# A change to a kernel

A Trainium2 kernel in raw Bass. Each change is traced through the code before it is run; then its result is given, and at the end why.

## The inputs

From the reference program:

~~~python
D_MODEL = 2048
BATCH = 1
SEQ = 256
DEPTH = 2
D_MIX = D_MODEL
D_POOL = D_MIX // 2
POOL_WINDOWS = (2, 4, 8, 16)
N_POOL_GROUPS = len(POOL_WINDOWS)
POOL_C = D_POOL // N_POOL_GROUPS
N_HEADS = 8
NOPE_DIM = 128
ROPE_DIM = 64
V_DIM = 128
D_ATT = N_HEADS * V_DIM
Q_LORA = D_MODEL // 4
KV_LORA = D_MODEL // 4
ROPE_THETA = 10000.0
Q_BLOCK = 128
D_IN = D_POOL + Q_LORA + KV_LORA + ROPE_DIM
D_FF = 5632
CONV_W = 3
PLE_DIM = 256
EPS = 1e-6
kernel_name = 'hybrid_pool_mla_convffn_ple'
_drawn_inputs = setup_inputs
def setup_inputs(seed: int = 0) -> dict:
    key = jax.random.key(seed)
    ks = jax.random.split(key, 24)
    f32 = jnp.float32
    def nrm(k, shape, fan_in):
        return jax.random.normal(k, shape, f32) * (fan_in ** -0.5)
    def gain(k, shape):
        return 1.0 + 0.02 * jax.random.normal(k, shape, f32)
    return {
        'x': jax.random.normal(ks[0], (BATCH, SEQ, D_MODEL), f32),
        'p': jax.random.normal(ks[1], (DEPTH, BATCH, SEQ, PLE_DIM), f32),
        'positions': jnp.broadcast_to(jnp.arange(SEQ, dtype=jnp.int32), (BATCH, SEQ)),
        'norm_mix_g': gain(ks[2], (DEPTH, D_MODEL)),
        'w_in': nrm(ks[3], (DEPTH, D_MODEL, D_IN), D_MODEL),
        'pool_w': nrm(ks[4], (DEPTH, N_POOL_GROUPS, POOL_C, POOL_C), POOL_C),
        'pool_scale': gain(ks[5], (DEPTH, D_POOL)),
        'q_norm_g': gain(ks[6], (DEPTH, Q_LORA)),
        'w_uq': nrm(ks[7], (DEPTH, Q_LORA, N_HEADS * (NOPE_DIM + ROPE_DIM)), Q_LORA),
        'kv_norm_g': gain(ks[8], (DEPTH, KV_LORA)),
        'w_ukv': nrm(ks[9], (DEPTH, KV_LORA, N_HEADS * (NOPE_DIM + V_DIM)), KV_LORA),
        'w_out': nrm(ks[10], (DEPTH, D_MIX, D_MODEL), D_MIX),
        'norm_ffn_g': gain(ks[11], (DEPTH, D_MODEL)),
        'w_up': nrm(ks[12], (DEPTH, D_MODEL, 2 * D_FF), D_MODEL),
        'conv_w': nrm(ks[13], (DEPTH, CONV_W, D_FF), CONV_W),
        'conv_b': 0.01 * jax.random.normal(ks[14], (DEPTH, D_FF), f32),
        'w_down': nrm(ks[15], (DEPTH, D_FF, D_MODEL), D_FF),
        'norm_ple_g': gain(ks[16], (DEPTH, D_MODEL)),
        'w_ple': nrm(ks[17], (DEPTH, PLE_DIM, D_MODEL), PLE_DIM),
        'w_ple_gate': nrm(ks[18], (DEPTH, D_MODEL, D_MODEL), D_MODEL),
        'final_norm_g': gain(ks[19], (D_MODEL,)),
    }
def setup_inputs(seed=0):
    import zlib
    import numpy as np
    out = dict(_drawn_inputs(seed))
    spreads = {}
    factors = {'norm_mix_g': 3.844,
     'pool_scale': 3.944,
     'q_norm_g': 8.0,
     'kv_norm_g': 8.0,
     'norm_ffn_g': 3.499,
     'conv_b': 8.0,
     'norm_ple_g': 8.0,
     'final_norm_g': 2.917}
    for name, (base, spread) in spreads.items():
        noise = np.random.default_rng([zlib.crc32(name.encode()), seed]).standard_normal(out[name].shape)
        drawn = base * np.exp(spread * noise) if base else spread * noise
        out[name] = __import__('jax').numpy.asarray(drawn.astype(out[name].dtype))
    for name, factor in factors.items():
        out[name] = (out[name] * factor).astype(out[name].dtype)
    return out
~~~

## The kernel

This version passes the check below. Parts that the changes do not touch are left out, as marked.

~~~python
from contextlib import ExitStack
import numpy as np
import concourse.bass as bass
from concourse import mybir
P = 128
F32 = mybir.dt.float32
F32R = mybir.dt.float32r
I32 = mybir.dt.int32
ACT = mybir.ActivationFunctionType
ALU = mybir.AluOpType
POOL_WINDOWS = (2, 4, 8, 16)
HEADS, NOPE, ROPE, VDIM = 8, 128, 64, 128
# ... lines 13 to 17 left out
RAW_SLOTS = 4
HALF_SLOTS = 6
AHEAD = 4
POOL_SETUP = 44 + 4 * len(POOL_WINDOWS) + 4 * len(POOL_WINDOWS)
DVE_REDUCED = 18
# ... lines 23 to 28 stand in the diff
    units = d_ff // BLK
    kt = d_model // P
    per_block = kt // 4
    c, chunk = 0, {}
    for name, n in (("cq", per_block), ("ckr", 6), ("pool", 2 * per_block), ("uq", 3),
                    ("ukv", 4), ("poolw", 1), ("out", n_blk * per_block), ("ffn", units * 3 * per_block),
                    ("ple", n_blk * per_block + 2)):
        chunk[name] = c
# ... lines 37 to 48 stand in the diff
    for name, n in (("cq", 1), ("pool", 2)):
        for i in range(n):
            last[block[name] + i] = 2 * (chunk[name] + (i + 1) * per_block) - 1
    last[block["ckv"]] = 2 * chunk["ckr"] + 5
    last[block["kr"]] = 2 * chunk["ckr"] + 11
    last[block["qrope"]] = 2 * chunk["uq"] + 1
    last[block["qnope"] + 1] = 2 * chunk["uq"] + 5
    last[block["knope"] + 1] = 2 * chunk["ukv"] + 3
# ... lines 57 to 63 stand in the diff
    for i in range(n_blk):
        last[block["ple"] - n_blk + i] = 2 * (chunk["ple"] - n_blk + i) + 1
    return dict(last=last, n_blk=n_blk, units=units, kt=kt, chunk=chunk, chunks=c, block=block, blocks=b, job=job, jobs=j)
def head_jobs(first):
# ... lines 68 to 79 left out
def build(nc, x, p, positions, norm_mix_g, w_in, pool_w, pool_scale, q_norm_g, w_uq, kv_norm_g, w_ukv,
          w_out, norm_ffn_g, w_up, conv_w, conv_b, w_down, norm_ple_g, w_ple, w_ple_gate, final_norm_g, out):
    L, D, _ = w_in.shape
    S = x.shape[1]
# ... lines 84 to 87 left out
    TT = S // P
    plan = layer_plan(D, D_FF)
    N_BLK, UNITS, KT = plan["n_blk"], plan["units"], plan["kt"]
    CH, BL, JB = plan["chunk"], plan["block"], plan["job"]
    CHUNKS, BLOCKS, JOBS = plan["chunks"], plan["blocks"], plan["jobs"]
    LKT = LORA // P
    PKT = D_POOL // P
    UNIT_CHUNKS = 3 * (KT // 4)
    UNIT_HALVES = 2 * UNIT_CHUNKS
    SCALE = float(NOPE + ROPE) ** -0.5
    LW = (LORA + ROPE) // 2
    KVR = LORA - LW
# ... lines 100 to 108 stand in the diff
    TAP = [POOL_S + PKT + t * FKT for t in range(3)]
    BIAS = TAP[2] + FKT
# ... lines 111 to 114 left out
    with ExitStack() as ctx:
        def sb(name, shape, dt=F32, scope=ctx):
            return scope.enter_context(nc.sbuf_tensor(name, shape, dt))
        def sem(name):
            return ctx.enter_context(nc.semaphore(name))
# ... lines 120 to 122 left out
        rstd = {n: rstds[:, i, :] for i, n in enumerate(("mix", "q", "kv", "ffn", "ple", "final"))}
        band_lo = sb("band_lo", [P, len(POOL_WINDOWS), 16], F32R)
# ... lines 125 to 131 stand in the diff
        mask = sb("mask", [P, 2 * P])
        band_hi = sb("band_hi", [P, len(POOL_WINDOWS), 3 * P], F32R)
        krt = (sb("krt_hi", [P, 2, S], F32R), sb("krt_lo", [P, 2, S], F32R))
# ... lines 135 to 156 left out
        with ExitStack() as scope:
# ... lines 158 to 168 left out
            qrt = (sb("qrt_hi", [P, HEADS // 2, S], F32R, scope=scope),
                   sb("qrt_lo", [P, HEADS // 2, S], F32R, scope=scope))
            with ExitStack() as early:
                up_ = (sb("upool_hi", [P, TT, BLK], F32R, scope=early),
                       sb("upool_lo", [P, TT, BLK], F32R, scope=early))
# ... lines 174 to 183 stand in the diff
            sq_h = sb("sq_h", [P, TT, BLK], mybir.dt.bfloat16, scope=scope)
        with ExitStack() as scope:
            pw = sb("pw", [P, 2, TT, 2 * BLK], scope=scope)
            sg = sb("sg", [P, 2, TT, BLK], scope=scope)
        with ExitStack() as scope:
            fin_g = sb("fin_g", [P, D], scope=scope)
        acc = [ctx.enter_context(nc.psum_tensor(f"acc{i}", [P, 2, BLK], F32)) for i in range(2)]
        tps = ctx.enter_context(nc.psum_tensor("tps", [P, T_BANKS, BLK], F32))
# ... lines 192 to 197 left out
        w_used = sem("w_used")
        pair_ready = sem("pair_ready")
        acc_free = [sem(f"acc_free{i}") for i in range(2)]
        t_ready = sem("t_ready")
        t_done = sem("t_done")
# ... lines 203 to 219 left out
        rstd_done = sem("rstd_done")
# ... lines 221 to 230 left out
        qk_hi = sem("qk_hi")
# ... lines 232 to 234 left out
        e_done = sem("e_done")
        p_rec = sem("p_rec")
# ... lines 237 to 242 stand in the diff
        tanh_done = sem("tanh_done")
        g_done = sem("g_done")
# ... lines 245 to 254 left out
        DIFF = 2 * LKT
# ... lines 256 to 263 left out
            n = LATE[i % len(LATE)] // 2 * LW if 0 <= i < 2 * len(LATE) else HALF
            return (m % 2) * n, n
# ... lines 266 to 271 stand in the diff
            cols = slice(j * BLK, (j + 1) * BLK)
            eng.dma_start(h[:, :, cols], x.rearrange("o (t p) n -> p (o t) n", p=P)[:, :, cols]).then_inc(
# ... lines 274 to 276 left out
        def _(sp):
            def load(l, c, pieces):
                slot = c % RAW_SLOTS
                sp.wait_ge(lo_done, 2 * CHUNKS * l + 2 * c + 2)
                sp.sem_inc(slot_seen, 1)
                src, width, shape = pieces
                dst = raw[:, slot, 0:width]
                if shape is not None:
                    dst = dst.rearrange("p (a b) -> p a b", b=shape)
                sp.dma_start(dst, src).then_inc(raw_landed[slot], 16)
# ... lines 287 to 381 left out
        def _(pool):
# ... lines 383 to 436 left out
            def factor(done, src, dst, n_terms, step0, halved=False):
# ... lines 438 to 454 left out
                ins.then_inc(rstd_done, 1)
            STEPS = 4 + 2 + 2 + 4 + 5
            p_v = p.rearrange("l o (t p) n -> l p (o t) n", p=P)
            pool.sem_inc(rstd_done, 1)
            with pool.Fori(0, L) as l:
# ... lines 460 to 462 left out
                factor(5 * l + 1, sumsq_lat[:, 0, :], rstd["q"], C_LORA, STEPS * l + 4)
                pool.wait_ge(sq_lat_done, 2 * TT * l + 2 * TT)
# ... lines 465 to 471 stand in the diff
                pool.tensor_tensor(xa[1][:, 0:4, :], conv[:, :, :], xa[0][:, 0:4, :].bitcast(F32),
                                   ALU.subtract).then_inc(g_lo, 1)
# ... lines 474 to 476 left out
            pool.dma_start(fin_g[:, :], final_norm_g.rearrange("(o n) -> o n", o=1).broadcast_to([P, D])).then_inc(
# ... lines 478 to 480 left out
            pool.wait_ge(lo_done, 2 * CHUNKS * L + 2 * RAW_SLOTS)
            for t in range(TT):
                pool.tensor_tensor(h_g[:, t, :], h[:, t, 0:2 * BLK], fin_g[:, 0:2 * BLK], ALU.mult).then_inc(
                    fin_gained, 1)
            pool.wait_ge(rstd_done, 5 * L + 1)
# ... lines 486 to 503 left out
        def _(act):
# ... lines 505 to 513 left out
            def split(l, m):
                c = m // 2
                if m % (2 * CHUNKS) == 0:
                    act.wait_ge(first_landed, l * 16 + (m // (2 * CHUNKS) * 16 + 16))
# ... lines 518 to 520 left out
                act.wait_ge(w_used, l * (2 * CHUNKS) + m + 1)
                at, n = span(m)
                copy(w_hi[:, half_of(m), 0:n], raw[:, c % RAW_SLOTS, at:at + n], ACT.Copy).then_inc(hi_done, 1)
            def steps(l, a, b):
                for m in range(a, b):
# ... lines 526 to 532 stand in the diff
                ins.then_inc(done, 1)
            def mix_job(l, i):
                gained(l, JB["mix"] + i, xa, 2 * i, G_MIX + 2 * i, hT_hi)
# ... lines 536 to 545 left out
            copy(sin[:, :, :], red[:, 0], ACT.Sin).then_inc(act_setup, 1)
            copy(cos[:, :, :], red[:, 1], ACT.Sin).then_inc(act_setup, 1)
# ... lines 548 to 559 left out
            def whole(l, b, bank, dst, done):
                copy(dst, acc[b % 2][:, bank, :], ACT.Copy).then_inc(done, 1)
            with act.Fori(0, L) as l:
# ... lines 563 to 579 left out
                def latent(i):
# ... lines 581 to 587 left out
                    else:
                        for t in range(TT):
                            copy(kr_in[:, t, :], acc[b % 2][:, t, KVR:LW], ACT.Copy,
                                 scale=rstd["mix"][:, t:t + 1]).then_inc(kr_out, 1)
                        for t in range(TT):
                            copy(lat[:, i, t, LW:LORA], acc[b % 2][:, t, 0:KVR], ACT.Copy,
                                 scale=rstd["mix"][:, t:t + 1]).then_inc(acc_free[b % 2], 1)
                    for t in range(TT):
                        act.wait_ge(acc_free[b % 2], BLOCKS * l + 2 * (b // 2 + 1) + t + 1)
# ... lines 597 to 607 left out
                for t in range(TT):
                    copy(lat[:, 1, t, 0:LW], acc[b % 2][:, t, 0:LW], ACT.Copy,
                         scale=rstd["mix"][:, t:t + 1]).then_inc(acc_free[b % 2], 1)
# ... lines 611 to 617 stand in the diff
                for i in range(2):
                    gained(l, JB["ckv"] + i, xb, LAT_KV + 2 * i, G_KV + 2 * i, lat_hi)
                steps(l, 26, 28)
                def pooled(i):
                    b = BL["pool"] + i
                    block_ready(act, l, b)
                    for t in range(TT):
                        copy(up_[0][:, t, :], acc[b % 2][:, t, :], ACT.Copy,
                             scale=rstd["mix"][:, t:t + 1]).then_inc(upool_hi, 1)
# ... lines 627 to 633 stand in the diff
                pooled(0)
# ... lines 635 to 639 left out
                def qk(b, kt, number=None):
                    if number is None:
                        block_ready(act, l, b)
# ... lines 643 to 649 stand in the diff
                diffs(1)
                steps(l, 42, 44)
                qk(BL["knope"], K_T, 2)
                qk(BL["knope"] + 1, K_T + 4)
# ... lines 654 to 660 stand in the diff
                for i in range(2):
# ... lines 662 to 669 left out
                def pool_rows(n):
                    b = BL["poolw"] + n
                    block_ready(act, l, b)
                    for k in range(4):
                        kt = 4 * n + k
                        copy(xb[0][:, kt, :], acc[b % 2][:, k // 2, (k % 2) * S:(k % 2 + 1) * S], ACT.Copy,
                             scale=scalar_of(POOL_S + kt)).then_inc(ypool_hi, 1)
                for i in range(HEADS + 2):
                    if i == 0:
                        pool_rows(0)
# ... lines 680 to 689 stand in the diff
                        copy(prob[:, i % 2, 0:P], prob[:, i % 2, 0:P], ACT.Exp, bias=nmx[:, i % 2, 0:1],
                             scale=SCALE, accum_out=psums[:, i % 2, 0:1])
                        copy(prob[:, i % 2, P:3 * P], prob[:, i % 2, P:3 * P], ACT.Exp, bias=nmx[:, i % 2, 1:2],
                             scale=SCALE, accum_out=psums[:, i % 2, 1:2]).then_inc(e_done, 1)
# ... lines 694 to 715 left out
                def split_u(l, v, m):
# ... lines 717 to 720 left out
                    act.wait_ge(w_used, l * (2 * CHUNKS) + v * UNIT_HALVES + (m + 1))
                    copy(w_hi[:, half_of(m), :], raw[:, c % RAW_SLOTS, (m % 2) * HALF:(m % 2 + 1) * HALF],
                         ACT.Copy).then_inc(hi_done, 1)
                def unit(l, u, v, with_down):
                    m0 = 2 * CH["ffn"] + (16 if with_down else 0)
                    b0 = BL["ffn"] + (2 if with_down else 0)
# ... lines 727 to 755 stand in the diff
                act.wait_ge(g_done, UNITS * l + UNITS)
                copy(xa[0][:, 0:4, :], conv[:, :, :], ACT.Copy).then_inc(g_hi, 1)
                d0 = 2 * (CHUNKS - plan["n_blk"] * 4 - 2 - N_BLK)
                def ple_job(j):
# ... lines 760 to 766 stand in the diff
                e0 = d0 + 2 * N_BLK
                def pw_out(i):
                    for k in range(2):
# ... lines 770 to 774 left out
                        for t in range(TT):
                            copy(pw[:, i, t, k * BLK:(k + 1) * BLK], acc[b % 2][:, t, :], ACT.Copy).then_inc(
# ... lines 777 to 823 left out
        def _(dve):
# ... lines 825 to 870 left out
            def lo(dst, src, hi, gain=None):
                if gain is None:
                    return dve.tensor_tensor(dst, src, hi.bitcast(F32), ALU.subtract)
                return dve.scalar_tensor_tensor(dst, src, gain, hi.bitcast(F32), ALU.mult, ALU.subtract)
# ... lines 875 to 917 left out
            with dve.Fori(0, L) as l:
# ... lines 919 to 981 left out
                for t in range(TT):
# ... lines 983 to 989 left out
                    dve.tensor_tensor(tmp[0], q2, st, ALU.mult).then_inc(qr_step, 1)
                    dve.tensor_tensor(o2, q2, ct, ALU.mult)
                    dve.tensor_tensor(tmp[1], q1, st, ALU.mult).then_inc(acc_free[b % 2], 1)
                    dve.wait_ge(qr_step, 3 * TT * l + 3 * t + 1)
                    dve.tensor_tensor(o1, o1, tmp[0], ALU.subtract).then_inc(qr_step, 1)
                    dve.wait_ge(acc_free[b % 2], BLOCKS * l + 2 * (b // 2 + 1) + t + 1)
                    dve.tensor_tensor(o2, o2, tmp[1], ALU.add).then_inc(qr_step, 1)
                    dve.wait_ge(qr_step, 3 * TT * l + 3 * t + 3)
                steps(l, 38, 40)
                def qk(b, kt, number):
# ... lines 1000 to 1006 stand in the diff
                diffs(1)
# ... lines 1008 to 1011 left out
                for i in range(2):
                    job = JB["qrope"] + i
                    dve.wait_ge(qr_hi, 2 * l + i + 1)
                    two = lambda x: x[:, 2 * i:2 * i + 2, :].rearrange("p a b -> p (a b)")
                    lo(two(qrt[1]), tps[:, job % T_BANKS, :], two(qrt[0])).then_inc(t_done, 1)
                steps(l, 46, 48)
                for i in range(2):
                    b = BL["v"] + i
                    for t in range(TT):
                        dve.wait_ge(v_hi, 4 * l + 2 * i + t + 1)
                        lo(v[1][:, t, i * BLK:(i + 1) * BLK], acc[b % 2][:, t, :],
                           v[0][:, t, i * BLK:(i + 1) * BLK]).then_inc(acc_free[b % 2], 1)
                steps(l, 48, 50)
                def pool_rows(n):
                    b = BL["poolw"] + n
                    for i in range(4):
                        kt = 4 * n + i
                        if i % 2 == 0:
                            dve.wait_ge(ypool_hi, PKT * l + kt + 2)
                        ins = lo(xb[1][:, kt, :], acc[b % 2][:, i // 2, (i % 2) * S:(i % 2 + 1) * S],
                                 xb[0][:, kt, :], scalar_of(POOL_S + kt))
                        if i % 2:
                            ins.then_inc(acc_free[b % 2], 1)
                for i in range(HEADS + 2):
# ... lines 1036 to 1042 stand in the diff
                        dve.tensor_tensor_reduce(prob[:, k, P:3 * P], bank[:, P:3 * P], mask[:, :], 1.0, MASKED,
                                                 ALU.add, ALU.max, mx[:, k, 1:2]).then_inc(t_done, 1)
                        dve.wait_ge(t_done, JOBS * l + JS[i] + 1 + T_BANKS)
                        dve.tensor_scalar(nmx[:, k, :], mx[:, k, :], -SCALE, None, ALU.mult).then_inc(s_ready, 1)
# ... lines 1047 to 1050 left out
                    if i >= 2:
                        dve.wait_ge(y_hi, HEADS * l + i - 1)
                        lo(xb[1][:, PKT + i - 2, :], tps[:, JY[i - 2] % T_BANKS, 0:S],
                           xb[0][:, PKT + i - 2, :]).then_inc(t_done, 1)
                    if 1 <= i <= HEADS:
                        dve.wait_ge(pt_hi, HEADS * l + i)
                        lo(pt[1][:, :], tps[:, JT[i - 1] % T_BANKS, 0:3 * P], pt[0][:, :]).then_inc(t_done, 1)
# ... lines 1058 to 1069 left out
                def add_block(l, b, j, v, finished):
                    block_ready(dve, l, b, v)
                    for t in range(TT):
                        hb = h[:, t, j * BLK:(j + 1) * BLK]
                        dve.tensor_tensor(hb, acc[b % 2][:, t, :], hb, ALU.add).then_inc(acc_free[b % 2], 1)
                    if finished:
                        dve.wait_ge(acc_free[b % 2], BLOCKS * l + 2 * (b // 2 + 2))
                        dve.sem_inc(h_ready, 1)
# ... lines 1078 to 1093 left out
                add_block(l, BL["out"] + 3, 3, None, True)
                steps(l, 84, 86)
                out_job(3)
# ... lines 1097 to 1160 stand in the diff
                with dve.Fori(1, UNITS) as u:
                    unit(l, u, u - 1, True)
                d0 = 2 * (CHUNKS - 4 * N_BLK - 2 - N_BLK)
                e0 = d0 + 2 * N_BLK
                bd = BL["ple"] - N_BLK
                def ple_job(j):
                    for i in (2 * j, 2 * j + 1):
                        gained(l, JB["ple_norm"] + i, xb, 2 * i, G_PLE + 2 * i, hT_hi, 3 * HJ * l + 2 * HJ + i + 1)
# ... lines 1169 to 1175 stand in the diff
                    steps(l, d0 + 2 + 2 * j, d0 + 3 + 2 * j)
                    ple_job(j)
                    steps(l, d0 + 3 + 2 * j, d0 + 4 + 2 * j)
                def gate(j):
                    b = BL["ple"] + 2 + j + 2 * (j // 2)
                    if j < N_BLK - 1:
                        dve.wait_ge(acc_free[b % 2], BLOCKS * l + 2 * (b // 2 + 2))
                    if j % 2 == 0:
                        bp = BL["ple"] + 4 * (j // 2) + 1
                        dve.wait_ge(acc_free[bp % 2], BLOCKS * l + 2 * (bp // 2 + 2))
# ... lines 1186 to 1190 left out
                    def added(t):
                        hb = h[:, t, j * BLK:(j + 1) * BLK]
# ... lines 1193 to 1230 left out
        def _(pe):
# ... lines 1232 to 1239 left out
            def three(dst, a_hi, a_lo, b_hi, b_lo, first, last):
                pe.matmul(dst, a_hi, b_hi, start=first, stop=False)
                pe.matmul(dst, a_lo, b_hi, start=False, stop=False)
                return pe.matmul(dst, a_hi, b_lo, start=False, stop=last)
            def halves(l, m, v=None):
                base = l * (2 * CHUNKS) + (2 * RAW_SLOTS + m + 1) if v is None else \
                    l * (2 * CHUNKS) + v * UNIT_HALVES + (2 * RAW_SLOTS + m + 1)
                pe.wait_ge(lo_done, base)
                return w_hi[:, half_of(m), :], w_lo[:, half_of(m), :]
            def free_acc(l, b, v=None):
# ... lines 1250 to 1256 stand in the diff
                    free_acc(l, b, v)
                for k in range(2):
                    cols = slice(k * BLK, (k + 1) * BLK)
                    for t in range(TT):
                        tok = slice(t * P, (t + 1) * P)
                        ins = three(acc[b % 2][:, t, :], x[0][:, kt + k, tok], x[1][:, kt + k, tok], hi[:, cols],
                                    lo[:, cols], first and k == 0, last and k == 1)
                ins.then_inc(w_used, 1)
            def square_halves(l, m, b, x, a, z, v=None):
# ... lines 1266 to 1272 stand in the diff
            def block_split(l, b, v=None):
# ... lines 1274 to 1280 stand in the diff
                    for i in range(2):
                        ins = pe.transpose(bank[:, i * S + t * P:i * S + (t + 1) * P], tiles(t, i), ident[:, :])
                ins.then_inc(t_ready, 1)
# ... lines 1284 to 1295 left out
            with pe.Fori(0, L) as l:
# ... lines 1297 to 1497 left out
                square_halves(l, m_out, b_out + 3, xb, 0, 2)
                pe.wait_ge(h_ready, 3 * N_BLK * l + N_BLK + 3)
# ... lines 1500 to 1548 stand in the diff
                    unit(u, u - 1, True)
                m, b = 2 * (CH["ple"] - N_BLK), BL["ple"] - N_BLK
                pe.wait_ge(g_lo, UNITS * l + UNITS)
# ... lines 1552 to 1560 left out
                def last_rows(m, b):
                    for t in range(TT):
                        tok = slice(t * P, (t + 1) * P)
                        for i in range(5, KT // 2):
                            hi, lo = halves(l, m + i)
                            for k in range(2):
                                cols = slice(k * BLK, (k + 1) * BLK)
# ... lines 1568 to 1628 left out
~~~

## The check

Each version is built for the chip and then run in the instruction-level simulator with its race detector on. The run must end, and the outputs must be finite and agree with the reference within bounds. A version can fail by a data race, a semaphore race, a deadlock, NaN or inf, wrong values, a read of memory that it has not written, or a refusal by the build. The simulator fills memory that was never written with NaN and refuses most reads of bytes that still belong to an earlier tile.

## Change 1, to the kernel above

~~~diff
--- before.py
+++ after.py
@@ -23,6 +23,10 @@
 BLK = 512
 LATE = (6, 6, 4)
 T_BANKS = 4
+ACC_UNIT = 4
+JOB_UNIT = 8
+ROWS_JOBS = 5
+P_JOBS = 4
 WARM = 20
 def layer_plan(d_model, d_ff):
     n_blk = d_model // BLK
@@ -37,12 +41,14 @@
         c += n
     b, block = 0, {}
     for name, n in (("cq", 1), ("ckv", 1), ("kr", 1), ("pool", 2), ("qrope", 1), ("qnope", 2), ("knope", 2),
-                    ("v", 2), ("poolw", 2), ("out", n_blk), ("ffn", units * (2 + n_blk)), ("ple", 2 * n_blk)):
+                    ("v", 2), ("poolw", 2), ("out", n_blk), ("ffn", 2 + ACC_UNIT * (units - 1) + n_blk),
+                    ("ple", 2 * n_blk)):
         block[name] = b
         b += n
     j, job = 0, {}
     for name, n in (("mix", kt // 2), ("cq", 2), ("kr", 1), ("ckv", 2), ("diff", 4), ("qrope", 2),
-                    ("heads", 3 * HEADS), ("ffn_norm", kt // 2), ("ffn", 4 * units), ("p", 1), ("ple_norm", kt // 2)):
+                    ("heads", 3 * HEADS), ("ffn_norm", kt // 2), ("rows", ROWS_JOBS), ("ffn", 4 + JOB_UNIT * (units - 1)),
+                    ("p", P_JOBS), ("ple_norm", kt // 2)):
         job[name] = j
         j += n
     last = {}
@@ -57,7 +63,7 @@
     last[block["v"] + 1] = 2 * chunk["ukv"] + 7
     for i in range(2):
         last[block["poolw"] + i] = 2 * chunk["poolw"] + i
-    for name, ends in (("out", (11, 15, 23, 31)), ("ffn", (7, 15, 23, 31, 33, 35, 37, 39)),
+    for name, ends in (("out", (11, 15, 23, 31)), ("ffn", (7, 7, 23, 23, 33, 35)),
                        ("ple", (1, 1, 9, 17, 19, 19, 27, 35))):
         for i, m in enumerate(ends):
             last[block[name] + i] = 2 * chunk[name] + m
@@ -100,9 +106,17 @@
     assert 3 * LW <= HALF and sum(LATE) == KT
     assert TT == 2 and LORA == BLK and D_POOL == 2 * BLK and PLE == 2 * P and LKT == 4
     assert CHUNKS % RAW_SLOTS == 0 and 2 * CHUNKS % HALF_SLOTS == 0 and UNIT_CHUNKS % RAW_SLOTS == 0
-    assert BLOCKS % 2 == 0 and JOBS % T_BANKS == 0
+    assert BLOCKS % 2 == 0 and JOBS % T_BANKS == 0 and JB["ffn"] % T_BANKS == 0 and BL["ffn"] % 2 == 0
     JS, JT, JY = head_jobs(JB["heads"])
     LAST = plan["last"]
+    FFN_JOBS = JB["p"] - JB["ffn"]
+    TURNS = JOBS - (ROWS_JOBS - 1) - FFN_JOBS - (P_JOBS - 1)
+    def turned(l, job):
+        n = job
+        for name, skipped in (("rows", ROWS_JOBS - 1), ("ffn", FFN_JOBS), ("p", P_JOBS - 1)):
+            if job > JB[name]:
+                n -= skipped
+        return TURNS * l + (n + 1)
     G_MIX, G_FFN, G_PLE = 0, KT, 2 * KT
     POOL_S = 3 * KT
     FKT = D_FF // P
@@ -125,7 +139,8 @@
         raw = sb("raw", [P, RAW_SLOTS, CHUNK])
         w_hi = sb("w_hi", [P, HALF_SLOTS, HALF], F32R)
         w_lo = sb("w_lo", [P, HALF_SLOTS, HALF], F32R)
-        xa = (sb("xa_hi", [P, KT, S], F32R), sb("xa_lo", [P, KT, S], F32R))
+        x_both = sb("xa", [P, KT, 2, S], F32R)
+        xa = (x_both[:, :, 0, :], x_both[:, :, 1, :])
         xb = (sb("xb_hi", [P, KT, S], F32R), sb("xb_lo", [P, KT, S], F32R))
         h = sb("h", [P, TT, D])
         ident = sb("ident", [P, P])
@@ -174,10 +189,11 @@
             prob = sb("prob", [P, 2, 3 * P], scope=scope)
             pt = (sb("pt_hi", [P, 3 * P], F32R, scope=scope), sb("pt_lo", [P, 3 * P], F32R, scope=scope))
         with ExitStack() as scope:
-            gate_tok = sb("gate_tok", [P, TT, BLK], scope=scope)
-            up_tok = sb("up_tok", [P, TT, BLK], scope=scope)
+            gate_f = sb("gate_f", [P, 4, S], scope=scope)
+            up_f = sb("up_f", [P, 4, S], scope=scope)
             conv = sb("conv", [P, 4, S], scope=scope)
-            sig = sb("sig", [P, 4, S], scope=scope)
+            rstd_row = sb("rstd_row", [P, S], scope=scope)
+            sb("below_p", [P, 3, S], scope=scope)
             gt = (sb("gt_hi", [P, 4, S], F32R, scope=scope), sb("gt_lo", [P, 4, S], F32R, scope=scope))
             p_tok = sb("p_tok", [P, TT, PLE], scope=scope)
             ppt = (sb("ppt_hi", [P, 2, S], F32R, scope=scope), sb("ppt_lo", [P, 2, S], F32R, scope=scope))
@@ -237,6 +253,12 @@
         p_norm = sem("p_norm")
         pt_hi = sem("pt_hi")
         y_hi = sem("y_hi")
+        rows_wide = sem("rows_wide")
+        rows_done = sem("rows_done")
+        gate_step = sem("gate_step")
+        up_done = sem("up_done")
+        gate_lo = sem("gate_lo")
+        up_lo = sem("up_lo")
         conv_step = sem("conv_step")
         silu_done = sem("silu_done")
         conv_done = sem("conv_done")
@@ -266,6 +288,9 @@
         def block_ready(eng, l, b, v=None):
             base = l * (2 * CHUNKS) if v is None else l * (2 * CHUNKS) + v * UNIT_HALVES
             eng.wait_ge(w_used, base + (HALF_SLOTS + LAST[b] + 1))
+        def halves_used(eng, l, m, v=None):
+            base = l * (2 * CHUNKS) if v is None else l * (2 * CHUNKS) + v * UNIT_HALVES
+            eng.wait_ge(w_used, base + (HALF_SLOTS + m + 1))
         def scalar_of(col):
             return prm[:, col:col + 1]
         def load_x(eng, j):
@@ -465,7 +490,7 @@
                 factor(5 * l + 2, sumsq_lat[:, 1, :], rstd["kv"], C_LORA, STEPS * l + 6)
                 pool.wait_ge(sq_done, TT * (3 * N_BLK * l + SQ + N_BLK + 2))
                 factor(5 * l + 3, sumsq[:, :, :], rstd["ffn"], C_D, STEPS * l + 8)
-                pool.wait_ge(t_ready, JOBS * l + JB["ffn"] + 1)
+                block_ready(pool, l, BL["ffn"])
                 pool.dma_start(p_tok[:, :, :], p_v[bass.ds(l, 1)].rearrange("l p t n -> p (l t) n")).then_inc(
                     p_landed, 16)
                 pool.wait_ge(g_hi, UNITS * l + UNITS)
@@ -526,7 +551,7 @@
                     split(l, m + AHEAD)
             act.sem_inc(sq_done, TT)
             def gained(l, job, dst, kt, gain, done):
-                act.wait_ge(t_ready, JOBS * l + job + 1)
+                act.wait_ge(t_ready, turned(l, job))
                 for i in range(2):
                     ins = copy(dst[0][:, kt + i, :], tps[:, job % T_BANKS, i * S:(i + 1) * S], ACT.Copy,
                                scale=scalar_of(gain + i))
@@ -611,7 +636,7 @@
                 steps(l, 14, 20)
                 latent(1)
                 steps(l, 20, 26)
-                act.wait_ge(t_ready, JOBS * l + JB["kr"] + 1)
+                act.wait_ge(t_ready, turned(l, JB["kr"]))
                 bank = tps[:, JB["kr"] % T_BANKS, 0:S]
                 copy(krt[0][0:ROPE, 0, :], bank[0:ROPE], ACT.Copy)
                 copy(krt[0][ROPE:P, 1, :], bank[ROPE:P], ACT.Copy).then_inc(kr_hi, 1)
@@ -627,7 +652,7 @@
                 def diffs(i):
                     for k in range(2):
                         job = JB["diff"] + 2 * i + k
-                        act.wait_ge(t_ready, JOBS * l + job + 1)
+                        act.wait_ge(t_ready, turned(l, job))
                         kt = DIFF + 4 * i + 2 * k
                         copy(xb[0][:, kt:kt + 2, :].rearrange("p a b -> p (a b)"), tps[:, job % T_BANKS, :],
                              ACT.Copy).then_inc(diff_hi, 1)
@@ -643,7 +668,8 @@
                     else:
                         act.wait_ge(pair_ready, 5 * l + number)
                     for k in range(2):
-                        whole(l, b, k, xa[0][:, kt + 2 * k:kt + 2 * k + 2, :].rearrange("p a b -> p (a b)"), qk_hi)
+                        copy(xa[0][:, kt + 2 * k:kt + 2 * k + 2, :], acc[b % 2][:, k, :].rearrange(
+                            "p (a b) -> p a b", b=S), ACT.Copy).then_inc(qk_hi, 1)
                 qk(BL["qnope"], Q_T, 1)
                 qk(BL["qnope"] + 1, Q_T + 4)
                 steps(l, 40, 42)
@@ -654,7 +680,7 @@
                 steps(l, 44, 46)
                 for i in range(2):
                     job = JB["qrope"] + i
-                    act.wait_ge(t_ready, JOBS * l + job + 1)
+                    act.wait_ge(t_ready, turned(l, job))
                     copy(qrt[0][:, 2 * i:2 * i + 2, :].rearrange("p a b -> p (a b)"), tps[:, job % T_BANKS, :],
                          ACT.Copy).then_inc(qr_hi, 1)
                 steps(l, 46, 48)
@@ -680,10 +706,10 @@
                     if i == HEADS + 1:
                         steps(l, 49 + i, 50 + i)
                     if i >= 2:
-                        act.wait_ge(t_ready, JOBS * l + JY[i - 2] + 1)
+                        act.wait_ge(t_ready, turned(l, JY[i - 2]))
                         copy(xb[0][:, PKT + i - 2, :], tps[:, JY[i - 2] % T_BANKS, 0:S], ACT.Copy).then_inc(y_hi, 1)
                     if 1 <= i <= HEADS:
-                        act.wait_ge(t_ready, JOBS * l + JT[i - 1] + 1)
+                        act.wait_ge(t_ready, turned(l, JT[i - 1]))
                         copy(pt[0][:, :], tps[:, JT[i - 1] % T_BANKS, 0:3 * P], ACT.Copy).then_inc(pt_hi, 1)
                     if i < HEADS:
                         act.wait_ge(s_ready, HEADS * l + i + 1)
@@ -727,29 +753,24 @@
                     def go(a, b):
                         for m in range(a, b):
                             split_u(l, v, m0 + m + AHEAD)
-                    def at_block(k):
-                        block_ready(act, l, b0 + k, v)
-                    def rows_out(k, dst):
-                        at_block(k)
-                        for t in range(TT):
-                            copy(dst[:, t, :], acc[(b0 + k) % 2][:, t, :], ACT.Copy,
-                                 scale=rstd["ffn"][:, t:t + 1]).then_inc(acc_free[(b0 + k) % 2], 1)
                     if with_down:
                         go(0, 2)
-                        at_block(-1)
+                        halves_used(act, l, m0 - 1, v)
                         act.wait_ge(g_done, UNITS * l + u)
                         copy(gt[0][:, :, :], conv[:, :, :], ACT.Copy).then_inc(g_hi, 1)
-                    go(2, 8)
-                    if not with_down:
-                        act.wait_ge(rstd_done, 5 * l + 5)
-                    rows_out(0, gate_tok)
-                    go(8, 13)
+                    go(2, 9)
+                    for k in range(2):
+                        block_ready(act, l, b0 + k, v)
+                        copy(gate_f[:, 2 * k:2 * k + 2, :], acc[k][:, :, S:2 * S], ACT.Copy).then_inc(gate_lo, 1)
+                    go(9, 13)
                     act.wait_ge(conv_done, UNITS * l + u + 1)
-                    copy(sig[:, :, :], conv[:, :, :], ACT.Tanh, scale=0.5).then_inc(tanh_done, 1)
-                    go(13, 16)
-                    rows_out(1, up_tok)
+                    copy(gate_f[:, :, :], conv[:, :, :], ACT.Tanh, scale=0.5).then_inc(tanh_done, 1)
+                    go(13, 17 if with_down else 16)
+                    halves_used(act, l, m0 + 15, v)
+                    act.wait_ge(g_done, UNITS * l + u)
+                    copy(up_f[:, :, :], tps[:, :, S:2 * S], ACT.Copy).then_inc(up_lo, 1)
                     if with_down:
-                        go(16, 24)
+                        go(17, 24)
                 unit(l, 0, 0, False)
                 with act.Fori(1, UNITS) as u:
                     unit(l, u, u - 1, True)
@@ -760,7 +781,7 @@
                     for i in (2 * j, 2 * j + 1):
                         norm_job(JB["ple_norm"], i, xb, G_PLE)
                 steps(l, d0, d0 + 1)
-                act.wait_ge(t_ready, JOBS * l + JB["p"] + 1)
+                act.wait_ge(t_ready, turned(l, JB["p"]))
                 copy(ppt[0][:, :, :].rearrange("p a b -> p (a b)"), tps[:, JB["p"] % T_BANKS, :], ACT.Copy).then_inc(
                     p_hi, 1)
                 steps(l, d0 + 1, d0 + 3)
@@ -1000,7 +1021,9 @@
                     for k in range(2):
                         dve.wait_ge(qk_hi, 8 * l + number + k + 1)
                         two = lambda x: x[:, kt + 2 * k:kt + 2 * k + 2, :].rearrange("p a b -> p (a b)")
-                        lo(two(xa[1]), acc[b % 2][:, k, :], two(xa[0])).then_inc(acc_free[b % 2], 1)
+                        lo(xa[1][:, kt + 2 * k:kt + 2 * k + 2, :], acc[b % 2][:, k, :].rearrange(
+                            "p (a b) -> p a b", b=S), xa[0][:, kt + 2 * k:kt + 2 * k + 2, :]).then_inc(
+                                acc_free[b % 2], 1)
                 qk(BL["qnope"], Q_T, 0)
                 qk(BL["qnope"] + 1, Q_T + 4, 2)
                 steps(l, 40, 42)
@@ -1036,7 +1059,7 @@
                     k = i % 2
                     if i < HEADS:
                         bank = tps[:, JS[i] % T_BANKS]
-                        dve.wait_ge(t_ready, JOBS * l + JS[i] + 1)
+                        dve.wait_ge(t_ready, turned(l, JS[i]))
                         dve.sem_inc(scores_seen, 1)
                         dve.tensor_tensor_reduce(prob[:, k, 0:P], bank[:, 0:P], mask[:, P:2 * P], 1.0, MASKED,
                                                  ALU.add, ALU.max, mx[:, k, 0:1])
@@ -1097,64 +1120,96 @@
                 def unit(l, u, vv, with_down):
                     m0 = 2 * CH["ffn"] + (16 if with_down else 0)
                     b0 = BL["ffn"] + (2 if with_down else 0)
-                    j0 = JB["ffn"] + (4 if with_down else 0)
                     c0 = 8 * UNITS * l + 8 * u
                     def go(a, b):
                         for m in range(a, b):
                             split(l, m0 + m + AHEAD, vv)
-                    def job_ready(k):
-                        dve.wait_ge(t_ready, JOBS * l + 4 * vv + (j0 + k + 1))
                     def tap(t, ft):
                         return prm[:, bass.ds(4 * u + (TAP[t] + ft), 1)]
-                    def gate_t(ft):
-                        return tps[:, (j0 + ft // 2) % T_BANKS, (ft % 2) * S:(ft % 2 + 1) * S]
+                    def rows_spread():
+                        dve.wait_ge(rstd_done, 5 * l + 5)
+                        for t in range(TT):
+                            ins = dve.tensor_scalar(up_f[:, t, 0:P], ident[:, :], 0.0, rstd["ffn"][:, t:t + 1],
+                                                    ALU.mult, ALU.add)
+                        ins.then_inc(rows_wide, 1)
+                    def rows_kept():
+                        dve.wait_ge(t_ready, turned(l, JB["rows"]))
+                        dve.tensor_copy(rstd_row[:, :], tps[:, JB["rows"] % T_BANKS, 0:S]).then_inc(t_done, ROWS_JOBS)
+                        dve.wait_ge(t_done, JOBS * l + (JB["ffn"] + T_BANKS))
+                        dve.sem_inc(rows_done, 1)
+                    def by_row(x):
+                        return x, rstd_row[:, :].unsqueeze(1).broadcast_to([P, 4, S])
                     if with_down:
                         go(0, 2)
                         dve.wait_ge(g_hi, UNITS * l + u)
                         lo(gt[1][:, :, :], conv[:, :, :], gt[0][:, :, :]).then_inc(g_lo, 1)
-                    go(2, 11)
+                        go(2, 9)
+                    else:
+                        go(2, 4)
+                        rows_spread()
+                        go(4, 8)
+                        rows_kept()
+                        go(8, 9)
+                        dve.wait_ge(rows_done, l + 1)
+                    for k in range(2):
+                        dve.wait_ge(gate_lo, 2 * UNITS * l + 2 * u + (k + 1))
+                        dve.tensor_tensor(gate_f[:, 2 * k:2 * k + 2, :], acc[k][:, :, 0:S], gate_f[:, 2 * k:2 * k + 2, :],
+                                          ALU.add).then_inc(gate_step, 1)
+                        dve.wait_ge(gate_step, 3 * UNITS * l + 3 * u + (k + 1))
+                        dve.sem_inc(acc_free[k], 2)
+                    go(9, 10)
+                    dve.tensor_tensor(gate_f[:, :, :], *by_row(gate_f[:, :, :]), ALU.mult).then_inc(gate_step, 1)
+                    go(10, 11)
+                    dve.wait_ge(gate_step, 3 * UNITS * l + 3 * u + 3)
                     for ft in range(4):
-                        if ft % 2 == 0:
-                            job_ready(ft // 2)
-                        dve.tensor_scalar(conv[:, ft, :], gate_t(ft), tap(2, ft),
+                        dve.tensor_scalar(conv[:, ft, :], gate_f[:, ft, :], tap(2, ft),
                                           prm[:, bass.ds(4 * u + (BIAS + ft), 1)], ALU.mult,
                                           ALU.add).then_inc(conv_step, 1)
+                    go(11, 12)
                     for ft in range(4):
                         dve.wait_ge(conv_step, c0 + (ft + 1))
-                        dve.scalar_tensor_tensor(conv[:, ft, 1:S], gate_t(ft)[:, 0:S - 1], tap(1, ft), conv[:, ft, 1:S],
+                        dve.scalar_tensor_tensor(conv[:, ft, 1:S], gate_f[:, ft, 0:S - 1], tap(1, ft), conv[:, ft, 1:S],
                                                  ALU.mult, ALU.add).then_inc(conv_step, 1)
+                    go(12, 13)
                     for ft in range(4):
                         dve.wait_ge(conv_step, c0 + (4 + ft + 1))
-                        ins = dve.scalar_tensor_tensor(conv[:, ft, 2:S], gate_t(ft)[:, 0:S - 2], tap(0, ft),
+                        ins = dve.scalar_tensor_tensor(conv[:, ft, 2:S], gate_f[:, ft, 0:S - 2], tap(0, ft),
                                                        conv[:, ft, 2:S], ALU.mult, ALU.add)
-                        if ft % 2:
-                            ins.then_inc(t_done, 1)
-                    dve.wait_ge(t_done, JOBS * l + 4 * vv + (j0 + 2 + T_BANKS))
-                    dve.sem_inc(conv_done, 1)
-                    go(11, 14)
+                    ins.then_inc(conv_done, 1)
+                    go(13, 15)
                     dve.wait_ge(tanh_done, UNITS * l + u + 1)
-                    dve.scalar_tensor_tensor(conv[:, :, :], sig[:, :, :], 1.0, conv[:, :, :], ALU.add,
+                    dve.scalar_tensor_tensor(conv[:, :, :], gate_f[:, :, :], 1.0, conv[:, :, :], ALU.add,
                                              ALU.mult).then_inc(silu_done, 1)
-                    go(14, 16)
+                    go(15, 16)
+                    dve.wait_ge(silu_done, 2 * UNITS * l + 2 * u + 1)
+                    dve.tensor_tensor(conv[:, :, :], *by_row(conv[:, :, :]), ALU.mult).then_inc(silu_done, 1)
                     def gated():
-                        dve.wait_ge(silu_done, UNITS * l + u + 1)
-                        for k in range(2):
-                            job_ready(2 + k)
-                            two = conv[:, 2 * k:2 * k + 2, :].rearrange("p a b -> p (a b)")
-                            dve.scalar_tensor_tensor(two, tps[:, (j0 + 2 + k) % T_BANKS, :], 0.5, two, ALU.mult,
-                                                     ALU.mult).then_inc(t_done, 1)
-                        dve.wait_ge(t_done, JOBS * l + 4 * vv + (j0 + 4 + T_BANKS))
-                        dve.sem_inc(g_done, 1)
+                        dve.wait_ge(up_lo, UNITS * l + u + 1)
+                        dve.tensor_tensor(up_f[:, :, :], tps[:, :, 0:S], up_f[:, :, :], ALU.add).then_inc(up_done, 1)
+                        dve.wait_ge(up_done, UNITS * l + u + 1)
+                        dve.sem_inc(t_done, 4)
+                        dve.wait_ge(silu_done, 2 * UNITS * l + 2 * u + 2)
+                        dve.scalar_tensor_tensor(conv[:, :, :], up_f[:, :, :], 0.5, conv[:, :, :], ALU.mult,
+                                                 ALU.mult).then_inc(g_done, 1)
+                    def add_down(j):
+                        if j < 2:
+                            add_block(l, b0 + 2 + j, j, vv, False)
+                            return
+                        halves_used(dve, l, m0 + 17 + 2 * j, vv)
+                        for t in range(TT):
+                            hb = h[:, t, j * BLK:(j + 1) * BLK]
+                            dve.tensor_tensor(hb, tps[:, 2 * (j - 2) + t, :], hb, ALU.add).then_inc(t_done, 1)
                     if with_down:
-                        go(16, 19)
-                        add_block(l, b0 + 2, 0, vv, False)
+                        go(16, 17)
                         gated()
+                        go(17, 19)
+                        add_down(0)
                         go(19, 21)
-                        add_block(l, b0 + 3, 1, vv, False)
+                        add_down(1)
                         go(21, 23)
-                        add_block(l, b0 + 4, 2, vv, False)
+                        add_down(2)
                         go(23, 24)
-                        add_block(l, b0 + 5, 3, vv, False)
+                        add_down(3)
                     else:
                         gated()
                 unit(l, 0, 0, False)
@@ -1169,7 +1224,7 @@
                 steps(l, d0, d0 + 1)
                 dve.wait_ge(p_hi, l + 1)
                 two = lambda x: x[:, :, :].rearrange("p a b -> p (a b)")
-                lo(two(ppt[1]), tps[:, JB["p"] % T_BANKS, :], two(ppt[0])).then_inc(t_done, 1)
+                lo(two(ppt[1]), tps[:, JB["p"] % T_BANKS, :], two(ppt[0])).then_inc(t_done, P_JOBS)
                 steps(l, d0 + 1, d0 + 2)
                 for j in range(N_BLK):
                     add_block(l, bd + j, j, None, True)
@@ -1250,7 +1305,7 @@
                 if v is None:
                     pe.wait_ge(acc_free[b % 2], BLOCKS * l + 2 * (b // 2 + 1))
                 else:
-                    pe.wait_ge(acc_free[b % 2], BLOCKS * l + (2 + N_BLK) * v + 2 * (b // 2 + 1))
+                    pe.wait_ge(acc_free[b % 2], BLOCKS * l + ACC_UNIT * v + 2 * (b // 2 + 1))
             def square_half(l, m, b, x, kt, first, last, v=None):
                 hi, lo = halves(l, m, v)
                 if first:
@@ -1266,7 +1321,7 @@
                 for i in range(a, z):
                     square_half(l, m + i, b, x, 2 * i, i == 0, i == KT // 2 - 1, v)
             def new_job(l, job, v=None):
-                pe.wait_ge(t_done, JOBS * l + (job + 1) if v is None else JOBS * l + 4 * v + (job + 1))
+                pe.wait_ge(t_done, JOBS * l + (job + 1) if v is None else JOBS * l + JOB_UNIT * v + (job + 1))
                 return tps[:, job % T_BANKS]
             def jobs_split(l, job):
                 pe.wait_ge(t_done, JOBS * l + (job + 1 + T_BANKS))
@@ -1274,7 +1329,7 @@
                 if v is None:
                     pe.wait_ge(acc_free[b % 2], BLOCKS * l + 2 * (b // 2 + 2))
                 else:
-                    pe.wait_ge(acc_free[b % 2], BLOCKS * l + (2 + N_BLK) * v + 2 * (b // 2 + 2))
+                    pe.wait_ge(acc_free[b % 2], BLOCKS * l + ACC_UNIT * v + 2 * (b // 2 + 2))
             def turn(l, job, tiles, v=None):
                 bank = new_job(l, job, v)
                 for t in range(TT):
@@ -1500,49 +1555,79 @@
                 turn_h(l, JB["ffn_norm"], 4)
                 turn_h(l, JB["ffn_norm"], 5)
                 square_halves(l, m_out, b_out + 3, xb, 2, 8)
-                def down(m, b, g, v=None):
+                def down(m, b, g, v=None, job=None):
                     for i in range(2):
                         hi, lo = halves(l, m + i, v)
-                        if i == 0:
+                        if i == 0 and job is None:
                             free_acc(l, b, v)
                         for k in range(2):
                             cols = slice(k * BLK, (k + 1) * BLK)
                             for t in range(TT):
                                 tok = slice(t * P, (t + 1) * P)
                                 ft = 2 * i + k
-                                ins = three(acc[b % 2][:, t, :], g[0][:, ft, tok], g[1][:, ft, tok], hi[:, cols],
+                                if job is None:
+                                    dst = acc[b % 2][:, t, :]
+                                elif ft == 0:
+                                    dst = new_job(l, job + t, v)
+                                else:
+                                    dst = tps[:, (job + t) % T_BANKS]
+                                ins = three(dst, g[0][:, ft, tok], g[1][:, ft, tok], hi[:, cols],
                                             lo[:, cols], ft == 0, ft == 3)
                         ins.then_inc(w_used, 1)
                         yield i
+                def by_rows(m, bank, a, z, v):
+                    for i in range(a, z):
+                        hi, lo = halves(l, m + i, v)
+                        for n in range(4):
+                            dst = bank(n, i == 0)
+                            for k in range(2):
+                                kt = 2 * i + k
+                                cols = slice(k * BLK + n * P, k * BLK + (n + 1) * P)
+                                def wide(first, last):
+                                    return pe.matmul(dst, hi[:, cols], x_both[:, kt, :, :].rearrange("p a s -> p (a s)"),
+                                                     start=first, stop=last)
+                                def half():
+                                    return pe.matmul(dst[:, S:2 * S], lo[:, cols], xa[0][:, kt, :], start=False,
+                                                     stop=False)
+                                if kt < KT - 1:
+                                    wide(kt == 0, False)
+                                    ins = half()
+                                else:
+                                    half()
+                                    ins = wide(False, True)
+                        ins.then_inc(w_used, 1)
                 def unit(u, v, with_down):
                     m0 = 2 * CH["ffn"] + (16 if with_down else 0)
                     b0 = BL["ffn"] + (2 if with_down else 0)
                     j0 = JB["ffn"] + (4 if with_down else 0)
-                    def turn_rows(rows, b, k):
-                        block_split(l, b, v)
-                        for i in range(2):
-                            turn(l, j0 + k + i, lambda t, n: rows[:, t, (2 * i + n) * P:(2 * i + n + 1) * P], v)
+                    def gate_bank(n, first):
+                        if first and n % 2 == 0:
+                            free_acc(l, b0 + n // 2, v)
+                        return acc[n // 2][:, n % 2, :]
+                    def up_bank(n, first):
+                        return new_job(l, j0 + n, v) if first else tps[:, n]
                     if with_down:
-                        square_halves(l, m0, b0, xa, 0, 8, v)
+                        by_rows(m0, gate_bank, 0, 8, v)
                     else:
-                        square_halves(l, m0, b0, xa, 0, 2, v)
+                        by_rows(m0, gate_bank, 0, 2, v)
                         pe.wait_ge(h_ready, 3 * N_BLK * l + N_BLK + 4)
                         turn_h(l, JB["ffn_norm"], 6)
                         turn_h(l, JB["ffn_norm"], 7)
-                        square_halves(l, m0, b0, xa, 2, 6, v)
+                        by_rows(m0, gate_bank, 2, 6, v)
+                        pe.wait_ge(rows_wide, l + 1)
+                        bank = new_job(l, JB["rows"])
+                        for t in range(TT):
+                            ins = pe.transpose(bank[:, t * P:(t + 1) * P], up_f[:, t, 0:P], ident[:, :])
+                        ins.then_inc(t_ready, 1)
                         jobs_split(l, JB["ffn_norm"] + 7)
-                        square_halves(l, m0, b0, xa, 6, 8, v)
-                    square_halves(l, m0 + 8, b0 + 1, xa, 0, 3, v)
-                    turn_rows(gate_tok, b0, 0)
-                    square_halves(l, m0 + 8, b0 + 1, xa, 3, 8, v)
+                        by_rows(m0, gate_bank, 6, 8, v)
+                    by_rows(m0 + 8, up_bank, 0, 8, v)
                     if with_down:
                         pe.wait_ge(g_lo, UNITS * l + u)
                         for j in range(N_BLK):
-                            for i in down(m0 + 16 + 2 * j, b0 + 2 + j, gt, v):
-                                if j == 1 and i == 0:
-                                    turn_rows(up_tok, b0 + 1, 2)
-                    else:
-                        turn_rows(up_tok, b0 + 1, 2)
+                            for _ in down(m0 + 16 + 2 * j, b0 + 2 + j, gt, v,
+                                          None if j < 2 else j0 + 4 + 2 * (j - 2)):
+                                pass
                 jobs_split(l, JB["ffn_norm"] + 5)
                 unit(0, 0, False)
                 with pe.Fori(1, UNITS) as u:
~~~

### Trace

Step 1. The hunks in order.
- Constants: `ACC_UNIT = 4`, `JOB_UNIT = 8`, `ROWS_JOBS = 5`, `P_JOBS = 4`.
- Plan: new block and job counts, new `ends` for "ffn".
- `turned` gives a new `t_ready` count.
- `xa` becomes two interleaved views of `x_both`.
- Scope: `gate_f`, `up_f`, `rstd_row` and a pad `below_p` replace `gate_tok`, `up_tok`, `sig`.
- Six semaphores and `halves_used`.
- Pool: the `p_tok` load waits on `w_used`.
- ACT: `turned` waits; `qk` writes strided `xa`; the unit copies PSUM halves into `gate_f`, `up_f`.
- DVE: `qk`, score waits, a rewritten unit, `t_done` raised by `P_JOBS`.
- PE: `by_rows` puts gate in `acc` and up in `tps`; `down` may use `tps`; one transpose job for rstd.

Step 2. Plan numbers. Chunks start at out 26, ffn 42, ple 174, total 192. Blocks: ffn starts at 18 and has 2+40+4 = 46, so ple starts at 64 and BLOCKS is 72. Jobs: ffn_norm 43..50, rows 51..55, ffn 56..139, p 140..143, ple_norm 144..151, total 152. The asserts hold: 152 and 56 divide by 4, and 72 and 18 are even.

Step 3. Does `LAST` name the right halves? Unit 0 gate ends at m0+7, in blocks 18 and 19 (7, 7). Later units have m0 = 2*CH+16, so 23, 23 is m0+7, while 33 and 35 are m0+17 and m0+19, the ends of down 0 and 1. Down 2 and 3 use `halves_used` at m0+21 and m0+23. All agree.

Step 4. `t_ready`. Turns per layer: 43 + 8 + rows 1 + p 1 + 8 = 61 = `TURNS`. `turned(rows)` = 52. `turned(p)` = 140-4-84+1 = 53. `turned(144)` = 144-4-84-3+1 = 54. The new up groups never increment `t_ready`, so the counts match.

Step 5. `t_done`, which starts at 4 because job j waits for j+1. After ffn_norm 7 it is 55, which meets `jobs_split(...+7)`. The rows copy adds 5, giving 60, as `rows_kept` awaits. Unit 0 up jobs 56..59 wait 57..60. `gated` adds 4: 64, and jobs 60..63 wait 61..64. In v=0 the next `gated` gives 68; down jobs 64..67 wait 65..68, so they start only after the up banks are read. Four `add_down` increments give 72; v=1 up jobs 68..71 wait 69..72. The last trip ends at 144; p waits 141, adds 4 to make 148, and ple_norm 144 waits 145. Banks: j0 is a multiple of 4, so `tps[:, n]` is job j0+n, and `2 * (j - 2) + t` is the bank of j0+4+2(j-2)+t.

Step 6. `acc_free`. Block 18 waits 20 and block 20 waits 22; gate adds 2 to each side by `sem_inc`. Block 22 waits 24, v=1 block 20 waits 26, and block 60 waits 62 = 2+2*30. The `sem_inc` runs on the sequencer: can it fire before the read of `acc[k]` ends? `dve.wait_ge(gate_step, ... + (k + 1))` precedes it, and `gate_lo` already marks the ACT read complete.

Step 7. Bank collisions. ACT reads `acc[k]` columns S:2S, and DVE reads the same banks only after `gate_lo`. ACT on `acc[1]` beside DVE on `acc[0]` is different banks. For `tps`, `up_lo` separates ACT from DVE, and `halves_used(m0 + 15)` separates PE from ACT. PE then works in `acc` until `gated` frees `tps`.

Step 8. `by_rows` arithmetic. The wide matmul yields w_hi·x_hi in 0:256 and w_hi·x_lo in 256:512; `half` adds w_lo·x_hi to the latter. The first matmul in each bank starts over all 512 columns, the rest accumulate. The Trainium skill's PSUM page says that a first matmul clears bits over its own 2 KiB bank; the four groups lie in four banks, so none clears another's. N=512 fits one bank. Slice `k*BLK + n*P` picks feature tile n of row tile 2i+k, matching `square_half`'s layout. `dst` of the last tile stops in the wide one, which covers the bank.

Step 9. The rstd row. `ident * 0.0 + rstd[:, t]` spreads token p's factor along partition p; its transpose puts it in column t*128+p on every partition. Gate is scaled before the conv. Up is unscaled, but `conv` is multiplied by the row after silu, so the product is right: (tanh+1)·c·rstd·0.5·up. `rstd_row` is read only after the `t_done` wait at 60.

Step 10. Can the row job hang? DVE `go(4, 8)` makes lo m0+11, which needs half m0+5 used. PE uses m0+5 before `wait_ge(rows_wide)`, and `rows_wide` was issued before `go(4, 8)`. `rstd_done` 5l+5 hangs on Pool and the squares of h, whose last block DVE added before the unit; the square lines are left out. `go(8, 9)` needs m0+6 used, which follows the transposes. No cycle.

Step 11. Gate now needs both `acc` buffers at its first half. Block 17 must be added first: DVE's `add_block(out + 3)` needs only half 83 used, which precedes gate. It does not wait for gate.

Step 12. Later units. ACT `go(13, 17)` reaches hi m0+20, needing m0+14 used. DVE `go(16, 17)` makes lo m0+20 before `gated`. PE reaches m0+15 on lo from `go(11, 12)`, then down 0 and 1 on `acc`, up to m0+19, with lo from `go(15, 16)`. Down 2 waits for `gated`, which needs only `up_lo` and silu. Half m0+21 comes from `go(17, 19)` after it. DVE `go(12, 13)` wants hi m0+16, which ACT gives in `go(9, 13)` ahead of its `conv_done` wait. It moves on.

Step 13. Reuse of SBUF. ACT's write of `gate_f` in unit u follows its wait on `g_done` = 11l+u, after the last silu read. `up_f` has the same wait; in unit 0 the transposes that read it precede m0+15 on PE. Tanh overwrites `gate_f` after `conv_done`, the last tap, and VectorE is FIFO. DVE read-after-write pairs have waits: `gate_step` 3, `conv_step` c0+ft+1 and c0+4+ft+1, `silu_done` 1 and 2, `up_done`. The next `gt` write waits `halves_used(m0 - 1)`.

Step 14. Space and aliases. 4096·3+1024+3072 = 16384 bytes, equal to the old four buffers, so `p_tok` keeps its place beyond `pw` and `sg`. Its load now follows unit 0's gate, which follows `rows_wide` and thus the end of the norm. `rows_spread` writes `up_f` only after the ffn rstd, so attention and `sq_h` are finished. The exact lower layout is left out.

Step 15. Operands. Each DVE op has at most one PSUM tensor input. Both SBUF inputs start at partition 0. Strided `xa` views keep one partition step. `wide` needs xa_lo: kt 0..11 follow `jobs_split(...+5)`, kt 12..15 follow `+7`. Other uses of `xa` that flatten two tiles could break if among left-out lines; the printed ones were rewritten. Whether an engine increment of 5 or 4, or `unsqueeze`, is accepted is not settled by printed lines; the skill's quick reference mentions 1 for compute semaphores, but step 5 depends only on the sum.

Step 16. Weighing. No count, bank or buffer was found wrong. The riskiest access is down 2 and 3 writing the `tps` banks that held up; `new_job(l, job + t, v)` against `dve.sem_inc(t_done, 4)` after `up_done` closes it. What remains is a builder refusal or an unseen flatten of `xa`. The forecast is a pass.

Verdict before the run: it passes the check (chance of passing: 83 in 100).

### Result

The version passed the check.

## Why change 1 passed

A near version failed with a data race:

~~~text
RaceCondition: Single-core race (core 0)
WRITE(sg) without proper synchronization with prior op READ(ppt_hi) which is PE instruction #5629, but this WRITE is only synchronized with PE instructions through #5626.
Prior Instruction I-7787 :  PE Matmult out=[dt.float32@acc0_set:[[1024, 128], [1, 512]]] in=[dt.float32r@w_lo_set:[[6144, 128], [1, 512]], dt.float32r@ppt_hi_set:[[512, 128], [1, 128]]] start_tensor_calc=False stop_tensor_calc=False tile_size=(128, 128) tile_position=(0, 0) 
[cut]
~~~

From that version to this one:

~~~diff
--- before.py
+++ after.py
@@ -193,9 +193,10 @@
             up_f = sb("up_f", [P, 4, S], scope=scope)
             conv = sb("conv", [P, 4, S], scope=scope)
+            rstd_row = sb("rstd_row", [P, S], scope=scope)
+            sb("below_p", [P, 3, S], scope=scope)
             gt = (sb("gt_hi", [P, 4, S], F32R, scope=scope), sb("gt_lo", [P, 4, S], F32R, scope=scope))
             p_tok = sb("p_tok", [P, TT, PLE], scope=scope)
             ppt = (sb("ppt_hi", [P, 2, S], F32R, scope=scope), sb("ppt_lo", [P, 2, S], F32R, scope=scope))
             sq_h = sb("sq_h", [P, TT, BLK], mybir.dt.bfloat16, scope=scope)
-            rstd_row = sb("rstd_row", [P, S], scope=scope)
         with ExitStack() as scope:
             pw = sb("pw", [P, 2, TT, 2 * BLK], scope=scope)
~~~

The easiest place to break is the `with ExitStack() as scope:` overlay of the FFN buffers with `pw` and `sg`. By the declared shapes, and assuming both scopes start at one base, `pw` takes bytes 0 to 16384 and `sg` takes 16384 to 24576 per partition.

In this version `gate_f`, `up_f`, `conv`, `rstd_row` and `below_p` sum to 3·4096 + 1024 + 3072 = 16384. The two `gt` tiles end at 24576, so `p_tok` starts there and `ppt_hi` covers 26624 to 28672, past `sg`. The unused `sb("below_p", [P, 3, S], scope=scope)`, with `rstd_row` moved ahead of `gt`, keeps that.

The near version does not have those 4096 bytes ahead of `gt`: it has no `below_p`, and its `rstd_row` comes after `sq_h`. Its `gt` ends at 20480, `p_tok` covers 20480 to 22528 and `ppt_hi` 22528 to 24576, inside `sg`. The message names that pair: a write of `sg` ordered with PE only through #5626, while PE #5629 reads `ppt_hi`. The rule, from the message, is that a write must be synchronized with earlier reads of its bytes. Here nothing has to order this pair, because the bytes differ.

The counts also close: 152 jobs, 72 blocks, 61 turns, and `new_job` against the `t_done` increments guards the shared `tps` banks.

On a chip. No chip run of this version is shown, and a pass in the simulator leaves that open.

The trace in hindsight. The forecast was right. Step 14 decided it: it summed 16384 bytes, "equal to the old four buffers", and placed `p_tok` "beyond `pw` and `sg`", which is what the near version loses. Step 16 ranked the `tps` reuse as riskiest instead and did not mention the overlay. Step 15 left open whether increments of 4 and 5 and `unsqueeze` are accepted, and whether a left-out line flattens `xa`; the pass settles these for the build and simulator only. Steps 10 and 14 leaned partly on left-out lines.

To carry over. When buffers in a scope that a later scope overlays are resized, removed or reordered, add up the byte offsets of every later tile and compare them with the next scope's tiles, counting an unused buffer as a possible guard.
